# A change to a kernel

A Trainium2 kernel in raw Bass. Each change is traced through the code before it is run; then its result is given, and at the end why.

## The inputs

From the reference program:

~~~python
D_MODEL = 1024
BATCH = 1
SEQ = 1024
DEPTH = 1
DEC_BATCH = 8
DEC_SEQ = 4
PAST_LEN = 4096
PAGE_SIZE = 128
MIX_WIDTH = D_MODEL
N_ATT_HEADS = 4
ATT_HEAD_DIM = MIX_WIDTH // (4 * N_ATT_HEADS)
ATT_V_DIM = 2 * ATT_HEAD_DIM
ATT_WIDTH = N_ATT_HEADS * ATT_V_DIM
QK_WIDTH = N_ATT_HEADS * 2 * ATT_HEAD_DIM
CONV_WIDTH = MIX_WIDTH - ATT_WIDTH
CONV_K = 3
PROJ_WIDTH = 2 * QK_WIDTH + ATT_WIDTH + 3 * CONV_WIDTH
NUM_BUCKETS = 32
MAX_DISTANCE = 128
PEER_HEADS = 8
PEER_N_KEYS = 128
PEER_N_EXPERTS = PEER_N_KEYS * PEER_N_KEYS
PEER_TOPK = 16
PEER_KEY_DIM = 256
PEER_HALF = PEER_KEY_DIM // 2
PEER_BLOCK = 128
QUERY_BLOCK = 128
LN_EPS = 1e-5
DEEPNORM_ALPHA = (2.0 * DEPTH) ** 0.25
DEEPNORM_BETA = (8.0 * DEPTH) ** -0.25
kernel_name = "hybrid_diffattn_shortconv_peer_decode_step"
~~~

The reference program's inputs, by name, type and shape:

~~~text
x_prompt: float32 [1, 1024, 1024]
x_sample: float32 [8, 4, 1024]
cache_k: float32 [1, 320, 128, 4, 2, 64]
cache_v: float32 [1, 320, 128, 4, 128]
state_conv: float32 [1, 8, 2, 512]
page_table: int32 [8, 32]
c_prompt: float32 [1, 1024]
c_sample: float32 [8, 1024]
rel_bias: float32 [32, 4]
w_ada: float32 [1, 1024, 6144]
b_ada: float32 [1, 6144]
w_in: float32 [1, 1024, 3072]
lambda_q1: float32 [1, 64]
lambda_k1: float32 [1, 64]
lambda_q2: float32 [1, 64]
lambda_k2: float32 [1, 64]
subln_w: float32 [1, 128]
conv_w: float32 [1, 3, 512]
w_out: float32 [1, 1024, 1024]
ln1_g: float32 [1, 1024]
ln1_b: float32 [1, 1024]
w_pq: float32 [1, 1024, 2048]
sub_keys: float32 [1, 8, 2, 128, 128]
peer_u: float32 [1, 16384, 1024]
peer_v: float32 [1, 16384, 1024]
ln2_g: float32 [1, 1024]
ln2_b: float32 [1, 1024]
~~~

## The kernel

This version passes the check below. Parts that the changes do not touch are left out, as marked.

~~~python
import math
from contextlib import ExitStack
import numpy as np
import concourse.bass as bass
from concourse import mybir
F32 = mybir.dt.float32
U32 = mybir.dt.uint32
I32 = mybir.dt.int32
ALU = mybir.AluOpType
ACT = mybir.ActivationFunctionType
AX = mybir.AxisListType.X
ds = bass.ds
P = 128
D = 1024
KD = D // P
SEQ = 1024
TILES = SEQ // P
NB, NT = 8, 4
NS = NB * NT
NC = 1 + NB
H, DH, DV = 4, 64, 128
AW = H * DV
PAGES = 32
POOL = 320
# ... lines 25 to 34 left out
BANK = 512
# ... lines 36 to 41 left out
def take(eng, sem, n=1):
    eng.wait_ge(sem, n)
    eng.sem_inc(sem, -n)
class Steps:
    def __init__(self, eng, sem):
        self.eng, self.sem, self.n = eng, sem, 0
# ... lines 48 to 50 left out
    def done(self):
        self.eng.wait_ge(self.sem, self.n)
    def reset(self):
        if self.n:
            self.done()
            self.eng.sem_inc(self.sem, -self.n)
            self.n = 0
    def tell(self, *sems):
        self.done()
        for s in sems:
            self.eng.sem_inc(s, 1)
def flat(ap):
    return ap.rearrange("p a n -> p (a n)")
def over(ap, n):
    return ap.unsqueeze(2).to_broadcast([ap.shape[0], ap.shape[1], n])
def build(nc, A):
    with ExitStack() as top:
# ... lines 68 to 75 left out
        def sbuf(stack, name, shape, dt=F32):
            return stack.enter_context(nc.sbuf_tensor("sb_" + name, shape, dt))
        psum = top.enter_context(nc.psum_tensor("psum", [P, 8, BANK], F32))
# ... lines 79 to 82 left out
        ident = sbuf(top, "ident", [P, P])
# ... lines 84 to 89 left out
        with ExitStack() as mid:
# ... lines 91 to 93 left out
            o_att = sbuf(mid, "o_att", [P, TILES + 1, AW])
            o_convT = sbuf(mid, "o_convT", [P, H, SEQ + NS])
# ... lines 96 to 108 left out
def condition(nc, A, sem, sbuf, psum, mod_dram, ident, sel, ones, modT, lam, eps, **_):
    NBLK, SL = 12, 3
    with ExitStack() as st:
# ... lines 112 to 126 left out
        with nc.Block() as block:
            @block.sync
            def _(sp):
                sp.dma_start(c[0:1, :], A["c_prompt"]).then_inc(consts, 16)
                sp.dma_start(c[1:NC, :], A["c_sample"]).then_inc(consts, 16)
                sp.dma_start(ident[:], A["const_ident"]).then_inc(consts, 16)
# ... lines 133 to 135 left out
                with sp.Fori(0, NBLK // SL) as i:
                    for u in range(SL):
                        take(sp, w_free[u])
                        sp.dma_start(w[:, u], w_v[:, :, ds((i * SL + u) * BANK, BANK)]).then_inc(w_land[u], 16)
                        sp.dma_start(b[:, u, :], A["b_ada"][:, ds((i * SL + u) * BANK, BANK)]).then_inc(w_land[u], 16)
# ... lines 141 to 144 left out
            def _(act):
# ... lines 146 to 148 left out
                nc.scalar.copy(cT[:], psum[:, 2, 0:KD * NC].rearrange("p (k c) -> p k c", k=KD)).then_inc(cT_sbuf, 1)
                with act.Fori(0, NBLK // 6) as i:
                    for n in range(6):
                        take(act, m_psum[n % 2])
                        act.sem_inc(w_free[n % SL], 1)
                        nc.scalar.copy(mod[:, ds((i * 6 + n) * BANK, BANK)], psum[0:NC, n % 2, :]).then_inc(m_free[n % 2], 1)
# ... lines 155 to 212 left out
def project(nc, A, sem, sbuf, psum, ident, modT, qT, kT, v, o_convT, **_):
    with ExitStack() as outer, ExitStack() as st:
# ... lines 215 to 233 left out
        def tiles(eng, body):
            with eng.Fori(0, TILES // 2) as i:
                for u in range(2):
                    body(u, i * 2 + u)
            body(0, None)
        with nc.Block() as block:
            @block.sync
            def _(sp):
                sp.dma_start(w[:, :, 0:2 * AW], w_v[:, :, 0:2 * AW]).then_inc(S["w_land"], 16)
                sp.dma_start(w[:, :, 2 * AW:3 * AW], w_v[:, :, 2 * AW:3 * AW]).then_inc(S["w_land"], 16)
                def body(u, t):
                    take(sp, D2["x_free"][u])
                    if t is None:
                        sp.dma_start(x[0:NS, u, :], xs).then_inc(D2["x_land"][u], 16)
                    else:
                        sp.dma_start(x[:, u, :], flat(x_t[:, ds(t, 1), :])).then_inc(D2["x_land"][u], 16)
# ... lines 250 to 255 left out
                def body(u, t):
                    n = NS if t is None else P
                    take(pe, D2["x_land"][u], 16)
                    take(pe, D2["xT_free"][0])
                    for k in range(KD):
                        ins = nc.tensor.transpose(psum[:, k // 4, (k % 4) * P:(k % 4) * P + n],
                                                  x[0:n, u, k * P:(k + 1) * P], ident[0:n, 0:n])
                    ins.then_inc(D2["xT_ready"][0], 1)
                    take(pe, D2["hT_ready"][u])
                    for j in range(3):
                        take(pe, D2["proj_free"][0])
                        for k in range(KD):
                            ins = nc.tensor.matmul(psum[0:n, 2 + j, :], hTt[:, u, k, 0:n], w[:, k, j * AW:(j + 1) * AW],
                                                   start=(k == 0), stop=(k == KD - 1))
                        ins.then_inc(D2["proj_ready"][0], 1)
                    take(pe, D2["qk_ready"][u])
                    take(pe, D2["qkT_free"][0])
                    for j in range(2 * H):
                        ins = nc.tensor.transpose(psum[:, 5 + j // 4, (j % 4) * P:(j % 4) * P + n],
                                                  qk[0:n, u, j * P:(j + 1) * P], ident[0:n, 0:n])
                    ins.then_inc(D2["qkT_psum"][0], 1)
                tiles(pe, body)
            @block.scalar
            def _(act):
# ... lines 280 to 282 left out
                def body(u, t):
                    n = NS if t is None else P
                    at = SEQ if t is None else t * P
                    for j in range(3):
                        take(act, D2["proj_ready"][0])
                        if j == 0:
                            take(act, D2["stored"][u], 32)
                        if j < 2:
                            step(nc.scalar.copy(qk[0:n, u, j * AW:(j + 1) * AW], psum[0:n, 2 + j, :]))
                        else:
                            step(nc.scalar.copy(vo[0:n, u, :], psum[0:n, 2 + j, :]))
                        step.tell(D2["proj_free"][0])
                        if j == 1:
                            act.sem_inc(D2["qk_ready"][u], 1)
                    if t is None:
                        act.dma_start(ks_out, qk[0:NS, u, AW:2 * AW]).then_inc(D2["stored"][u], 16)
                        act.dma_start(vs_out, vo[0:NS, u, :]).then_inc(D2["stored"][u], 16)
                        step(nc.scalar.copy(v[0:NS, TILES, :], vo[0:NS, u, :]))
                    else:
                        act.dma_start(flat(k_out[:, ds(t, 1), :]), qk[:, u, AW:2 * AW]).then_inc(D2["stored"][u], 16)
                        act.dma_start(flat(v_out[:, ds(t, 1), :]), vo[:, u, :]).then_inc(D2["stored"][u], 16)
                        step(nc.scalar.copy(flat(v[:, ds(t, 1), :]), vo[:, u, :]))
                    take(act, D2["qkT_psum"][0])
                    src = psum[:, 5:7, :].rearrange("p b (h n) -> p b h n", h=H)
                    step(nc.scalar.mul(qT[:, :, ds(at, n)], src[:, 0, :, 0:n], DH ** -0.5))
                    step(nc.scalar.copy(kT[:, :, ds(at, n)], src[:, 1, :, 0:n]))
                    step.tell(D2["qkT_free"][0])
                    step.reset()
# ... lines 311 to 319 left out
                def body(u, t):
                    take(dve, D2["xT_ready"][0])
                    if t is not None:
                        for k in range(KD):
                            src = psum[:, k // 4, (k % 4) * P:(k % 4 + 1) * P]
                            step(nc.vector.tensor_scalar(hTt[:, u, k, :], src, modT[:, 1, k, 0:1], modT[:, 0, k, 0:1],
                                                         ALU.mult, ALU.add))
                        step.tell(D2["hT_ready"][u], D2["xT_free"][0], D2["x_free"][u])
                        step(nc.vector.tensor_copy(hT[:, :, ds(t * P, P)], hTt[:, u]))
                    else:
                        for k in range(KD):
                            src = psum[:, k // 4, (k % 4) * P:(k % 4) * P + NS].rearrange("p (b t) -> p b t", t=NT)
                            dst = hTt[:, u, k, 0:NS].rearrange("p (b t) -> p b t", t=NT)
                            step(nc.vector.tensor_tensor(dst, src, over(modT[:, 1, k, 1:NC], NT), ALU.mult))
                        step.done()
                        for k in range(KD):
                            dst = hTt[:, u, k, 0:NS].rearrange("p (b t) -> p b t", t=NT)
                            step(nc.vector.tensor_tensor(dst, dst, over(modT[:, 0, k, 1:NC], NT), ALU.add))
                        step.tell(D2["hT_ready"][u], D2["xT_free"][0])
                        step(nc.vector.tensor_copy(hT[:, :, SEQ:SEQ + NS], hTt[:, u, :, 0:NS]))
                    step.reset()
                tiles(dve, body)
        st.close()
        conv(nc, A, sem, sbuf, psum, hT, o_convT)
def conv(nc, A, sem, sbuf, psum, hT, o_convT):
    with ExitStack() as st:
# ... lines 346 to 364 left out
        with nc.Block() as block:
            @block.sync
            def _(sp):
# ... lines 368 to 373 left out
                with sp.Fori(0, H) as c:
                    for j in range(3):
                        take(sp, free[j])
                        sp.dma_start(w[:, j], w_v[:, :, ds(c * P + COL[j], P)]).then_inc(land[j], 16)
# ... lines 378 to 400 left out
            def _(act):
                with act.Fori(0, H) as c:
                    for part, (at, n) in enumerate(PARTS):
# ... lines 404 to 408 left out
                        nc.scalar.copy(gc[:, at:at + n], where(part, 0)).then_inc(gc_ready, 1)
            @block.vector
            def _(dve):
# ... lines 412 to 417 left out
                with dve.Fori(0, H) as c:
# ... lines 419 to 444 left out
                    step(nc.vector.tensor_copy(zslast[:, ds(c, 1)].rearrange("p a b r -> p (a b) r"), zs[:, :, NT:NT + 2]))
                    step.reset()
                dve.sem_inc(last_ready, 1)
def prompt_attention(nc, A, sem, sbuf, psum, toep_dram, ident, ones, lam, qT, kT, v, o_att, **_):
    with ExitStack() as st:
# ... lines 450 to 452 left out
        bias = sbuf(st, "bias_now", [P, H, SEQ])
        e = sbuf(st, "scores", [P, 2, 2, SEQ])
        wgt = sbuf(st, "weights", [P, SEQ])
        wT = sbuf(st, "weightsT", [P, TILES, P])
        mx, nmx = sbuf(st, "row_max", [P, 2, 2]), sbuf(st, "neg_max", [P, 2, 2])
        z, rz = sbuf(st, "row_sum", [P, 2, 2]), sbuf(st, "row_scale", [P, 2])
        names = ("staged_pe staged_dve stage_free s_ready s_free e_ready p_ready w_ready w_free wT_psum wT_free wT_ready "
                 "o_ready o_free").split()
        T = {n: sem("at_" + n) for n in names}
        dve_c, act_c, pool_c = sem("at_dve"), sem("at_act"), sem("at_pool")
        def tiles(eng, body):
            for nb in (1, 2):
                with eng.Fori(0, TILES // 2) as i:
                    body(i + (nb - 1) * (TILES // 2), nb)
        with nc.Block() as block:
            @block.gpsimd
            def _(pool):
                step = Steps(pool, pool_c)
                def body(t, nb):
                    take(pool, T["stage_free"])
                    step(nc.gpsimd.tensor_copy(q_now[:], qT[:, :, ds(t * P, P)]))
                    step(nc.gpsimd.tensor_copy(bias[:, :, 0:nb * BANK], strip[:, :, ds(SEQ - t * P, nb * BANK)]))
                    step.tell(T["staged_pe"], T["staged_dve"])
                    step.reset()
                tiles(pool, body)
            @block.tensor
            def _(pe):
# ... lines 480 to 482 left out
                pe.sem_inc(T["o_free"], 1)
                def scores(h, nb):
                    take(pe, T["s_free"])
                    for m in range(2):
                        for b in range(nb):
                            ins = nc.tensor.matmul(psum[:, 2 * m + b, :], q_now[m * DH:(m + 1) * DH, h, :],
                                                   kT[m * DH:(m + 1) * DH, h, b * BANK:(b + 1) * BANK], start=True, stop=True)
                    ins.then_inc(T["s_ready"], 1)
                def values(h, nb):
                    take(pe, T["w_ready"])
                    take(pe, T["wT_free"])
                    for j in range(4 * nb):
                        ins = nc.tensor.transpose(psum[:, 4 + j // 4, (j % 4) * P:(j % 4 + 1) * P],
                                                  wgt[:, j * P:(j + 1) * P], ident[:])
                    ins.then_inc(T["wT_psum"], 1)
                    take(pe, T["wT_ready"])
                    if h == 0:
                        take(pe, T["o_free"])
                    for j in range(4 * nb):
                        ins = nc.tensor.matmul(psum[:, 6, h * DV:(h + 1) * DV], wT[:, j, :], v[:, j, h * DV:(h + 1) * DV],
# ... lines 503 to 505 left out
                def body(t, nb):
                    take(pe, T["staged_pe"])
                    scores(0, nb)
                    for h in range(H):
                        if h + 1 < H:
                            scores(h + 1, nb)
                        values(h, nb)
                tiles(pe, body)
            @block.vector
            def _(dve):
                step = Steps(dve, dve_c)
                dve.sem_inc(T["stage_free"], 1)
                def biased(h, nb):
                    take(dve, T["s_ready"])
                    u = h % 2
                    for m in range(2):
                        step(nc.vector.tensor_tensor_reduce(
                            e[:, u, m, 0:nb * BANK], flat(psum[:, 2 * m:2 * m + nb, :]), bias[:, h, 0:nb * BANK], 1.0, MASKED,
                            ALU.add, ALU.max, mx[:, u, m:m + 1]))
                    step.done()
                    step(nc.vector.tensor_scalar(nmx[:, u, :], mx[:, u, :], -1.0, None, ALU.mult))
# ... lines 527 to 529 left out
                def combined(h, nb):
# ... lines 531 to 534 left out
                    step(nc.vector.tensor_tensor(rz[:, 1:2], rz[:, 1:2], lam[:, 1:2], ALU.mult))
                    step.done()
                    step(nc.vector.tensor_scalar(e[:, u, 1, 0:nb * BANK], e[:, u, 1, 0:nb * BANK], rz[:, 1:2], None, ALU.mult))
                    step.done()
                    take(dve, T["w_free"])
                    step(nc.vector.scalar_tensor_tensor(out=wgt[:, 0:nb * BANK], in0=e[:, u, 0, 0:nb * BANK], scalar=rz[:, 0:1],
                                                        in1=e[:, u, 1, 0:nb * BANK], op0=ALU.mult, op1=ALU.add))
                    step.tell(T["w_ready"])
                def body(t, nb):
                    take(dve, T["staged_dve"])
                    biased(0, nb)
                    for h in range(H):
                        if h + 1 < H:
                            biased(h + 1, nb)
                        combined(h, nb)
                    step.reset()
                tiles(dve, body)
            @block.scalar
            def _(act):
                step = Steps(act, act_c)
                def exps(h, nb):
                    take(act, T["e_ready"])
                    u = h % 2
                    for m in range(2):
                        step(nc.scalar.activation(e[:, u, m, 0:nb * BANK], e[:, u, m, 0:nb * BANK], ACT.Exp,
                                                  bias=nmx[:, u, m:m + 1], accum_out=z[:, u, m:m + 1]))
                    step.tell(T["p_ready"])
                def turned(h, nb):
                    take(act, T["wT_psum"])
                    act.sem_inc(T["w_free"], 1)
                    step(nc.scalar.copy(wT[:, 0:4 * nb, :].rearrange("p j n -> p (j n)"), flat(psum[:, 4:4 + nb, :])))
                    step.tell(T["wT_ready"], T["wT_free"])
                def body(t, nb):
                    exps(0, nb)
                    for h in range(H):
                        if h + 1 < H:
                            exps(h + 1, nb)
                        turned(h, nb)
                    take(act, T["o_ready"])
                    step(nc.scalar.copy(flat(o_att[:, ds(t, 1), :]), psum[:, 6, :]))
                    step.tell(T["o_free"])
                    step.reset()
                tiles(act, body)
def toeplitz(nc, A, sem, sbuf, psum, toep_dram, strip):
    with ExitStack() as st:
# ... lines 580 to 585 left out
        cuts = [(a, min(BANK, TOEP - a)) for a in range(0, TOEP, BANK)]
        with nc.Block() as block:
# ... lines 588 to 600 left out
            def _(pe):
                pe.wait_ge(wide, 1)
                pe.wait_ge(land, 32)
                for h in range(H):
                    if h >= 2:
                        pe.wait_ge(ev, h - 1)
                    for n, (a, w) in enumerate(cuts):
# ... lines 608 to 618 left out
            def _(act):
                for h in range(H):
                    act.wait_ge(ps, h + 1)
                    f = psum[:, 4 * (h % 2):4 * (h % 2) + 4, :].rearrange("p b n -> p (b n)")[:, 0:TOEP]
                    nc.scalar.copy(rows[:, h, :], f).then_inc(ev, 1)
def sample_attention(nc, A, sem, sbuf, psum, ident, lam, qT, kT, v, o_att, **_):
    R = H * 2 * NT
    CH = 4
    NCH = PAGES // CH
    WROW = 2 + AW + NB * R
    with ExitStack() as st:
        pt = sbuf(st, "page_table", [1, NB * PAGES], I32)
        kp = sbuf(st, "k_pages", [P, 2, CH, AW])
        vp = sbuf(st, "v_pages", [P, 2, CH, AW])
        kpT = sbuf(st, "k_pagesT", [P, 2, H, CH * P])
# ... lines 634 to 642 left out
        vb = sbuf(st, "v_new", [NT, NB, AW])
        vb_now = sbuf(st, "v_new_now", [NT, AW])
        sc = sbuf(st, "scores_s", [R, PAST + NT])
        pT = sbuf(st, "probsT", [P, PAGES + 1, R])
# ... lines 647 to 650 left out
        om = sbuf(st, "o_masked", [R, AW])
        zero = sbuf(st, "zeros_s", [R, NS + AW])
        T = {n: sem("sa_" + n) for n in
             ("tab small q_ready bias_psum setup k_free0 k_free1 k_land0 k_land1 v_free0 v_free1 v_land0 v_land1 "
              "kT_act kT_dve kT_done_act kT_done_dve kT_free_act kT_free_dve s_ready s_free s_copied q_now max_ready "
              "exp_ready z_ready pT_psum pT_ready pT_free o_psum om_ready om_free sum_ready").split()}
        dve_c, act_c = sem("sa_dve"), sem("sa_act")
        EXPS, VSLOT = NCH // 2, 3
        def exp_cols(p):
            return slice(p * 2 * BANK, (p + 1) * 2 * BANK + (NT if p == EXPS - 1 else 0))
        def samples(eng, body):
            body(0, None)
            with eng.Fori(0, NB - 1) as i:
                body(i + 1, i)
            body(None, NB - 1)
        with nc.Block() as block:
            @block.sync
            def _(sp):
                sp.dma_start(pt[:], A["page_table"].rearrange("(a b) n -> a (b n)", a=1)).then_inc(T["tab"], 16)
                sp.dma_start(rel[0:BUCKETS, :], A["rel_bias"]).then_inc(T["small"], 16)
                sp.dma_start(hot[:], A["const_tail"]).then_inc(T["small"], 16)
                sp.dma_start(rows[:], A["const_rows"]).then_inc(T["small"], 16)
                for b in range(NB):
                    sp.dma_start(vb[:, b, :], v[b * NT:(b + 1) * NT, TILES, :]).then_inc(T["small"], 16)
                sp.wait_ge(T["tab"], 16)
                cache_k = A["cache_k"][0].rearrange("g p h m d -> g p (h m d)")
                cache_v = A["cache_v"][0].rearrange("g p h d -> g p (h d)")
# ... lines 678 to 687 stand in the diff
                            load(cache_k, kp, "k", b, c)
                        if prev is not None and c >= NCH // 2:
                            for j in range(2):
                                load(cache_v, vp, "v", prev, 2 * (c - NCH // 2) + j)
                samples(sp, body)
            @block.tensor
            def _(pe):
# ... lines 695 to 709 left out
                def turn_keys(c):
                    u = c % 2
                    take(pe, T[f"k_land{u}"], 16 * CH)
                    for h in range(H):
                        who = "act" if h % 2 else "dve"
                        take(pe, T[f"kT_free_{who}"])
                        for g in range(CH):
                            ins = nc.tensor.transpose(psum[:, h, g * P:(g + 1) * P], kp[:, u, g, h * P:(h + 1) * P], ident[:])
# ... lines 718 to 726 left out
                def score_new(b):
                    take(pe, T["s_free"])
                    for h in range(H):
                        ins = nc.tensor.matmul(psum[0:R, 4, 0:NT], q_now[:, h, :], kT[:, h, ds(b * NT + SEQ, NT)],
                                               start=(h == 0), stop=(h == H - 1))
                    ins.then_inc(T["s_ready"], 1)
                def turn_probs(g):
# ... lines 734 to 736 left out
                    for j in range(8 if g < EXPS else 1):
# ... lines 738 to 740 left out
                        ins = nc.tensor.transpose(psum[0:n, 5, col:col + R], ex[:, at:at + n], ident[0:R, 0:R])
                    ins.then_inc(T["pT_psum"], 1)
                def values(c):
                    take(pe, T[f"v_land{c % 2}"], 16 * CH)
                    if c % 2 == 0:
                        take(pe, T["pT_ready"])
                    for g in range(CH):
                        ins = nc.tensor.matmul(psum[0:R, 7, :], pT[:, c * CH + g, :], vp[:, c % 2, g, :],
                                               start=(c == 0 and g == 0), stop=False)
                    ins.then_inc(T[f"v_free{c % 2}"], 1)
                def body(b, prev):
                    if b is not None:
                        take(pe, T["q_now"])
                        turn_keys(0)
                    for c in range(NCH):
                        if b is not None:
                            if c + 1 < NCH:
                                turn_keys(c + 1)
                            score(c)
                        if prev is not None:
                            if 1 <= c <= EXPS + 1:
                                turn_probs(c - 1)
                            if VSLOT <= c < VSLOT + NCH // 2:
                                values(2 * (c - VSLOT))
                                values(2 * (c - VSLOT) + 1)
                            if c == VSLOT + NCH // 2 - 1:
                                take(pe, T["pT_ready"])
                                nc.tensor.matmul(psum[0:R, 7, :], pT[0:NT, PAGES, :], vb_now[:],
                                                 start=False, stop=True).then_inc(T["o_psum"], 1)
                    if b is not None:
                        score_new(b)
                    if prev is not None:
                        take(pe, T["om_ready"])
                        nc.tensor.matmul(psum[0:NS, 6, :], comb[:], om[:], start=False, stop=False,
                                         skip_group_check=True).then_inc(T["om_free"], 1)
# ... lines 776 to 780 left out
            def _(act):
                step = Steps(act, act_c)
                act.wait_ge(T["setup"], 1)
                def copy_keys(c):
                    for h in (1, 3):
# ... lines 786 to 788 left out
                        step(nc.scalar.copy(kpT[:, c % 2, h, :], psum[:, h, :]))
                        step.tell(T["kT_done_act"], T["kT_free_act"])
                def body(b, prev):
                    if b is not None:
                        copy_keys(0)
                    for c in range(NCH):
                        if b is not None and c + 1 < NCH:
                            copy_keys(c + 1)
                        if prev is not None and c < EXPS:
                            if c == 0:
                                take(act, T["max_ready"])
                            s = exp_cols(c)
                            step(nc.scalar.activation(ex[:, s], sc[:, s], ACT.Exp, bias=nmx[:], accum_out=z[:, c:c + 1]))
                            step.tell(*([T["exp_ready"]] + ([T["z_ready"]] if c == EXPS - 1 else [])))
                        if b is not None:
                            take(act, T["s_ready"])
                            step(nc.scalar.activation(sc[:, c * BANK:(c + 1) * BANK], psum[0:R, 4, :], ACT.Identity, bias=far[:]))
                            step.tell(T["s_free"], T["s_copied"])
                    if b is not None:
                        take(act, T["s_ready"])
                        step(nc.scalar.activation(sc[:, PAST:PAST + NT], psum[0:R, 4, 0:NT], ACT.Identity, bias=far[:]))
                        step.tell(T["s_free"], T["s_copied"])
                    step.reset()
                samples(act, body)
                act.wait_ge(T["sum_ready"], 1)
                nc.scalar.copy(o_att[0:NS, TILES, :], psum[0:NS, 6, :]).then_inc(act_c, 1)
                act.wait_ge(act_c, 1)
            @block.vector
            def _(dve):
# ... lines 818 to 827 left out
                for h in range(H):
                    for m in range(2):
                        part = slice(m * DH, (m + 1) * DH)
                        r = h * 2 * NT + m * NT
                        step(nc.vector.tensor_copy(q_all[part, :, h, r:r + NT],
                                                   qT[part, h, SEQ:SEQ + NS].rearrange("p (b t) -> p b t", t=NT)))
# ... lines 834 to 838 left out
                step(nc.vector.tensor_scalar(coef[:], rows[:, 1:2], lam[0:R, 1:2], rows[:, 0:1], ALU.mult, ALU.add))
                step.tell(T["setup"], T["setup"])
                step.reset()
                mask, combs = rows[:, 2:2 + AW], rows[:, 2 + AW:].rearrange("p (b n) -> p b n", b=NB)
# ... lines 843 to 847 left out
                def body(b, prev):
                    if b is not None:
                        step(nc.vector.tensor_copy(q_now[:], q_all[:, ds(b, 1)].rearrange("p a h r -> p (a h) r")))
                        step.tell(T["q_now"])
                        copy_keys(0)
                    if prev is not None:
                        step(nc.vector.tensor_copy(vb_now[:], vb[:, ds(prev, 1), :].rearrange("p a n -> p (a n)")))
                    for c in range(NCH):
                        if b is not None and c + 1 < NCH:
                            copy_keys(c + 1)
                        if b is not None:
                            take(dve, T["s_copied"])
                            if c < NCH - 1:
                                step(nc.vector.tensor_reduce(mxs[:, c:c + 1], sc[:, c * BANK:(c + 1) * BANK], AX, ALU.max))
                        if prev is not None and 1 <= c <= EXPS + 1:
# ... lines 863 to 867 left out
                            else:
                                step(nc.vector.tensor_copy(pT[0:NT, PAGES, :], psum[0:NT, 5, 0:R]))
                            step.tell(T["pT_ready"], T["pT_free"])
                        if prev is not None and c == EXPS + 1:
                            take(dve, T["z_ready"])
                            step(nc.vector.tensor_reduce(rz[:], z[:], AX, ALU.add))
# ... lines 874 to 876 left out
                            step(nc.vector.tensor_tensor(rz[:], rz[:], coef[:], ALU.mult))
                            step.done()
                            take(dve, T["om_free"])
                            step(nc.vector.tensor_scalar(comb[:], combs[:, ds(prev, 1), :].rearrange("p a n -> p (a n)"),
                                                         rz[:], None, ALU.mult))
                    if prev is not None:
                        take(dve, T["o_psum"])
                        step(nc.vector.tensor_tensor(om[:], psum[0:R, 7, :], mask, ALU.mult))
                        step.tell(T["om_ready"])
                    if b is not None:
                        take(dve, T["s_copied"])
                        step(nc.vector.tensor_tensor(sc[:, PAST - P:], sc[:, PAST - P:], tail[:], ALU.add))
                        step.done()
                        step(nc.vector.tensor_reduce(mxs[:, NCH - 1:NCH], sc[:, (NCH - 1) * BANK:], AX, ALU.max))
# ... lines 891 to 893 left out
                        step(nc.vector.tensor_scalar(nmx[:], mx[:], -1.0, None, ALU.mult))
                        step.tell(T["max_ready"])
                    step.reset()
# ... lines 897 to 899 left out
def bcast_rows(nc, psum, bank, lhsT, row_ap):
    for n in range(2):
        ins = nc.tensor.matmul(psum[:, bank + n, :], lhsT, row_ap[:, n * BANK:(n + 1) * BANK], start=True, stop=True)
    return ins
def mix(nc, A, sem, sbuf, psum, x1_dram, h2_dram, mod_dram, gate2, ident, sel, ones, eps, o_att, o_convT, **_):
    with ExitStack() as st:
        w = sbuf(st, "w_out", [P, KD, D])
        mod = sbuf(st, "mod_rest", [NC, 4 * D])
        gate = sbuf(st, "gate1", [P, 2, D])
        sc2, sh2 = sbuf(st, "scale2", [P, 2, D]), sbuf(st, "shift2", [P, 2, D])
        lnr = sbuf(st, "ln1_rows", [1, 2, D])
        lng = sbuf(st, "ln1", [P, 2, D])
# ... lines 912 to 921 stand in the diff
        h2 = sbuf(st, "h2_out", [P, 2, D])
        bn, ag, sd = sbuf(st, "bn1", [P, 2, 6]), sbuf(st, "ag1", [P, 2]), sbuf(st, "sd1", [P, 1])
# ... lines 924 to 929 stand in the diff
        h2_t = h2_dram[0:SEQ, :].rearrange("(t p) d -> p t d", p=P)
# ... lines 931 to 941 stand in the diff
                sp.dma_start(lnr[:, 0, :], A["ln1_g"]).then_inc(T["small"], 16)
                sp.dma_start(lnr[:, 1, :], A["ln1_b"]).then_inc(T["small"], 16)
                sp.dma_start(subr[:], A["subln_w"]).then_inc(T["small"], 16)
                sp.dma_start(mod[:], mod_dram[:, GATE1 * D:]).then_inc(T["small"], 16)
                sp.dma_start(w[:], A["w_out"][0].rearrange("(k p) n -> p k n", p=P)).then_inc(T["w_land"], 16)
                def body(u, t):
                    take(sp, T[f"x_free{u}"])
                    if t is None:
# ... lines 950 to 973 stand in the diff
                for n, (lhsT, row, _) in enumerate(ROWS):
                    if n >= 2:
                        take(pe, T["rows_free"])
                    bcast_rows(nc, psum, 4 + 2 * (n % 2), lhsT, row).then_inc(T["rows_psum"], 1)
# ... lines 978 to 998 stand in the diff
                for n in range(len(ROWS) + 1):
                    take(act, T["rows_psum"])
                    if n < len(ROWS):
                        step(nc.scalar.copy(ROWS[n][2], flat(psum[:, 4 + 2 * (n % 2):6 + 2 * (n % 2), :])))
                    else:
                        step(nc.scalar.mul(sub[:], psum[:, 4, 0:DV], 1.0 - LAM_INIT))
                    step.tell(T["rows_free"])
                step.tell(T["rows_ready"])
# ... lines 1007 to 1020 stand in the diff
                    take(act, T[f"x1_ready{u}"])
                    if t is None:
                        for g in range(P // NS):
                            rows = slice(SEQ + g * NS, SEQ + (g + 1) * NS)
                            act.dma_start(x1_dram[rows, :], x1[0:NS, u, :]).then_inc(T[f"stored{u}"], 16)
                            act.dma_start(h2_dram[rows, :], h2[0:NS, u, :]).then_inc(T[f"stored{u}"], 16)
                    else:
# ... lines 1028 to 1049 stand in the diff
                    step(nc.vector.reciprocal(rt[0:n, :], rt[0:n, :]))
# ... lines 1051 to 1062 stand in the diff
                                                        op0=ALU.mult, op1=ALU.add))
                    step.tell(T[f"x_free{u}"])
                    for c in range(2):
                        step(nc.vector.bn_stats(bn[0:n, c, :], t1[0:n, c * BANK:(c + 1) * BANK]))
                    step.done()
                    step(nc.vector.bn_aggr(ag[0:n, :], bn[0:n].rearrange("p a b -> p (a b)")))
                    step.tell(T["var_ready"])
                    take(dve, T["sd_ready"])
                    step(nc.vector.reciprocal(sd[0:n, :], sd[0:n, :]))
                    step.done()
                    step(nc.vector.tensor_scalar(t1[0:n, :], t1[0:n, :], ag[0:n, 0:1], sd[0:n, :], ALU.subtract, ALU.mult))
                    step.done()
                    step(nc.vector.tensor_tensor(t1[0:n, :], t1[0:n, :], lng[0:n, 0, :], ALU.mult))
                    step.done()
                    take(dve, T[f"stored{u}"], 32)
                    step(nc.vector.tensor_tensor(x1[0:n, u, :], t1[0:n, :], lng[0:n, 1, :], ALU.add))
                    step.done()
                    s = int(t is None)
                    step(nc.vector.tensor_tensor(h2[0:n, u, :], x1[0:n, u, :], sc2[0:n, s, :], ALU.mult))
                    step.done()
# ... lines 1083 to 1089 stand in the diff
    USES = SEL // RING
    with ExitStack() as st:
        w = sbuf(st, "w_pq", [P, KD, HP * P])
        subT = sbuf(st, "sub_keysT", [P, HP, PK])
        ring = sbuf(st, "ring", [P, RING, 2 * D])
        stage = sbuf(st, "index_stage", [P, 4, GROUP], U32)
        e_all = sbuf(st, "experts", [P, TILES + 1, SEL], U32)
        g_all = sbuf(st, "gates", [P, TILES + 1, SEL])
# ... lines 1098 to 1115 left out
        T = {n: sem("pr_" + n) for n in
             ("w_land consts rows_psum rows_free rows_ready sub_psum sub_free setup_pe "
              "hsel_land hsel_free_pe hsel_free_act hsel_now hT_psum hT_ready qp_psum qp_ready qT_psum qT_ready sc_psum sc_ready sc_free "
              "e_ready staged hcur_ready hcur_free dots_ready dots_free diag_ready diag_free f_psum f_free f_ready "
              "gx_ready gx_done g_ready var_ready sd_ready y_ready y_stored xres_land xres_free w_free").split()}
# ... lines 1121 to 1127 left out
        def run(eng, expert, select, finish=lambda t, c: None, tidy=lambda: None):
# ... lines 1129 to 1139 left out
            with eng.Fori(1, TILES - 1) as t:
                beside(t, t - 1, t + 1)
            beside(TILES - 1, TILES - 2, None)
            beside(None, TILES - 1, "none")
# ... lines 1144 to 1146 left out
        def index(t):
            return TILES if t is None else t
        def groups_of(t):
            return GROUPS // COPIES if t is None else GROUPS
        with nc.Block() as block:
            @block.sync
            def _(sp):
# ... lines 1154 to 1159 left out
                def select(t, c):
                    if c == 0:
                        take(sp, T["hsel_free_pe"])
                        take(sp, T["hsel_free_act"])
                        sp.dma_start(h_sel[:], flat(h2_t[:, ds(index(t), 1), :])).then_inc(T["hsel_land"], 16)
                def store(t):
# ... lines 1166 to 1168 left out
                    else:
                        sp.dma_start(flat(y_t[:, ds(t, 1), :]), f[:]).then_inc(T["y_stored"], 16)
                def residual(t):
                    take(sp, T["xres_free"])
                    sp.dma_start(x_res[:], flat(x1_t[:, ds(index(t), 1), :])).then_inc(T["xres_land"], 16)
# ... lines 1174 to 1176 left out
                with sp.Fori(0, TILES - 2) as i:
# ... lines 1178 to 1181 left out
                store(TILES - 2)
                residual(TILES - 1)
                store(TILES - 1)
# ... lines 1185 to 1188 left out
            def _(pool):
                step = Steps(pool, pool_c)
                def expert(t, c):
# ... lines 1192 to 1195 left out
                    for s in range(GROUP):
                        take(pool, slot_free[(c * GROUP + s) % RING])
                        if s == 0:
                            src = e_all[:, ds(index(t), 1), c * GROUP:(c + 1) * GROUP]
                            step(nc.gpsimd.tensor_copy(stage[:, c % 4, :], flat(src)))
# ... lines 1201 to 1205 left out
                run(pool, expert, lambda t, c: None, tidy=step.reset)
            @block.tensor
            def _(pe):
# ... lines 1209 to 1216 left out
                for j in range(HP):
                    ins = nc.tensor.transpose(psum[:, 4 + j // 4, (j % 4) * PK:(j % 4 + 1) * PK], qT[:, j, :], ident[:])
# ... lines 1219 to 1221 left out
                def expert(t, c):
# ... lines 1223 to 1227 left out
                    for s in range(GROUP):
                        take(pe, T["diag_ready"])
                        slot = (c * GROUP + s) % RING
                        for n in range(2):
                            ins = nc.tensor.matmul(psum[:, n, :], diag[:, c % 2, s, :], ring[:, slot, D + n * BANK:D + (n + 1) * BANK],
# ... lines 1233 to 1237 left out
                def select(t, c):
                    if c == 0:
                        take(pe, T["hsel_land"], 16)
                        for k in range(KD):
                            ins = nc.tensor.transpose(psum[:, 2 + k // 4, (k % 4) * P:(k % 4 + 1) * P], h_sel[:, k * P:(k + 1) * P], ident[:])
                        ins.then_inc(T["hT_psum"], 1)
                    elif c <= 8:
# ... lines 1245 to 1247 left out
                        for k in range(4 * half, 4 * half + 4):
                            ins = nc.tensor.matmul(psum[:, 4 + n, :], hT[:, k, :], w[:, k, n * BANK:(n + 1) * BANK],
# ... lines 1250 to 1252 left out
                    elif c in (9, 10):
# ... lines 1254 to 1258 left out
                        for j in range(8):
                            hp = (c - 9) * 8 + j
                            ins = nc.tensor.transpose(psum[:, 2 + j // 4, (j % 4) * P:(j % 4 + 1) * P], sc[:, hp, :], ident[:])
# ... lines 1262 to 1270 left out
            def _(act):
                step = Steps(act, act_c)
                act.wait_ge(T["rows_psum"], 1)
                step(nc.scalar.copy(lng[:, 0], flat(psum[:, 0:2, :])))
                step(nc.scalar.copy(lng[:, 1], flat(psum[:, 2:4, :])))
                step(nc.scalar.copy(subT[:].rearrange("p j n -> p (j n)"), flat(psum[:, 4:8, :])))
                step.tell(T["rows_ready"], T["hsel_free_act"])
                step.reset()
                def expert(t, c):
# ... lines 1280 to 1282 left out
                    if c == 0:
                        take(act, T["hcur_free"])
                        take(act, T["g_ready"])
                        step(nc.scalar.copy(h_cur[:], h_sel[:]))
# ... lines 1287 to 1291 left out
                    for s in range(GROUP):
                        k = c * GROUP + s
                        step(nc.scalar.activation(wgt[:, u, s:s + 1], act_g[:, u, s:s + 1], ACT.Copy,
                                                  scale=g_all[:, ds(index(t), 1), k:k + 1].rearrange("p a b -> p (a b)")))
                    step.done()
                    take(act, T["diag_free"])
                    for s in range(GROUP):
                        nc.scalar.activation(diag[:, u, s, :], (fold if t is None else ident)[:], ACT.Copy,
                                             scale=wgt[:, u, s:s + 1]).then_inc(T["diag_ready"], 1)
                    if c == last:
# ... lines 1302 to 1304 left out
                        step(nc.scalar.copy(f[:], flat(psum[:, 0:2, :])))
                        step.tell(T["f_ready"], T["f_free"])
                def select(t, c):
                    if c == 0:
                        take(act, T["hT_psum"])
                        act.sem_inc(T["hsel_free_pe"], 1)
                        step(nc.scalar.copy(hT[:].rearrange("p k n -> p (k n)"), flat(psum[:, 2:4, :])))
                        step.tell(T["hT_ready"])
                    elif c in (2, 4, 6, 8):
# ... lines 1314 to 1317 left out
                        step(nc.scalar.copy(sc[:, 4 * n:4 * n + 4, :].rearrange("p j n -> p (j n)"), psum[:, 4 + n, :]))
# ... lines 1319 to 1511 left out
~~~

## The check

Each version is built for the chip and then run in the instruction-level simulator with its race detector on. The run must end, and the outputs must be finite and agree with the reference within bounds. A version can fail by a data race, a semaphore race, a deadlock, NaN or inf, wrong values, a read of memory that it has not written, or a refusal by the build. The simulator fills memory that was never written with NaN and refuses most reads of bytes that still belong to an earlier tile.

## Change 1, to the kernel above

~~~diff
--- before.py
+++ after.py
@@ -678,10 +678,11 @@
                 def load(cache, slots, x, b, c):
                     u = c % 2
                     take(sp, T[f"{x}_free{u}"])
-                    with sp.Fori(0, CH) as g:
-                        page = sp.value_load(pt[0:1, ds(g + (b * PAGES + c * CH), 1)], min_val=0, max_val=POOL - 1)
-                        sp.dma_start(slots[:, u, ds(g, 1), :].rearrange("p a n -> p (a n)"),
-                                     cache[ds(page, 1)].rearrange("a p n -> (a p) n")).then_inc(T[f"{x}_land{u}"], 16)
+                    pages = [sp.value_load(pt[0:1, ds(b * PAGES + (c * CH + g), 1)], min_val=0, max_val=POOL - 1)
+                             for g in range(CH)]
+                    for g, page in enumerate(pages):
+                        sp.dma_start(slots[:, u, g, :], cache[ds(page, 1)].rearrange("a p n -> (a p) n"))\
+                            .then_inc(T[f"{x}_land{u}"], 16)
                 def body(b, prev):
                     for c in range(NCH):
                         if b is not None:
@@ -912,10 +913,10 @@
         subr = sbuf(st, "subln_row", [1, DV])
         sub = sbuf(st, "subln", [P, DV])
         x = sbuf(st, "x_res", [P, 2, D])
-        o_now = sbuf(st, "o_now", [P, AW])
-        c_now = sbuf(st, "oc_now", [P, H, P])
-        sq = sbuf(st, "o_sq", [P, AW])
-        oT = sbuf(st, "oT", [P, H, P])
+        o_now = sbuf(st, "o_now", [P, 2, AW])
+        c_now = sbuf(st, "oc_now", [P, 2, H, P])
+        sq = sbuf(st, "o_sq", [P, 2, AW])
+        oT = sbuf(st, "oT", [P, 2, H, P])
         ss, rt = sbuf(st, "ss", [P, H]), sbuf(st, "rt", [P, H])
         t1 = sbuf(st, "t1", [P, D])
         x1 = sbuf(st, "x1_out", [P, 2, D])
@@ -924,6 +925,7 @@
         T = {n: sem("mx_" + n) for n in
              ("w_land small rows_psum rows_free staged o_free x_land0 x_land1 x_free0 x_free1 ss_ready rt_ready on_ready "
               "oT_psum oT_ready mix_psum mix_free var_ready sd_ready rows_ready x1_ready0 x1_ready1 stored0 stored1").split()}
+        TURN = (0, 5)
         dve_c, act_c, pool_c = sem("mx_dve"), sem("mx_act"), sem("mx_pool")
         x_t = A["x_prompt"][0].rearrange("(t p) d -> p t d", p=P)
         x1_t = x1_dram[0:SEQ, :].rearrange("(t p) d -> p t d", p=P)
@@ -931,11 +933,18 @@
         ROWS = [(sel[:, s], mod[:, (kind - GATE1) * D:(kind - GATE1 + 1) * D], dst[:, s])
                 for kind, dst in ((GATE1, gate), (SCALE2, sc2), (SHIFT2, sh2), (GATE2, gate2)) for s in range(2)]
         ROWS += [(ones[0:1, :], lnr[:, j, :], lng[:, j]) for j in range(2)]
-        def tiles(eng, body):
-            with eng.Fori(0, TILES // 2) as i:
+        def tiles(eng, ahead, rest):
+            ahead(0, 0)
+            with eng.Fori(0, TILES // 2 - 1) as i:
                 for u in range(2):
-                    body(u, i * 2 + u)
-            body(0, None)
+                    ahead(1 - u, i * 2 + (u + 1))
+                    rest(u, i * 2 + u)
+            for t in (TILES - 2, TILES - 1):
+                ahead(1 - t % 2, t + 1 if t + 1 < TILES else None)
+                rest(t % 2, t)
+            rest(0, None)
+        def nothing(u, t):
+            pass
         with nc.Block() as block:
             @block.sync
             def _(sp):
@@ -950,24 +959,24 @@
                         sp.dma_start(x[0:NS, u, :], A["x_sample"].rearrange("b t d -> (b t) d")).then_inc(T[f"x_land{u}"], 16)
                     else:
                         sp.dma_start(x[:, u, :], flat(x_t[:, ds(t, 1), :])).then_inc(T[f"x_land{u}"], 16)
-                tiles(sp, body)
+                tiles(sp, nothing, body)
             @block.gpsimd
             def _(pool):
                 step = Steps(pool, pool_c)
                 def body(u, t):
                     take(pool, T["o_free"])
                     if t is None:
-                        step(nc.gpsimd.tensor_copy(o_now[0:NS, :], o_att[0:NS, TILES, :]))
-                        step(nc.gpsimd.tensor_copy(c_now[:, :, 0:NS], o_convT[:, :, SEQ:SEQ + NS]))
+                        step(nc.gpsimd.tensor_copy(o_now[0:NS, u, :], o_att[0:NS, TILES, :]))
+                        step(nc.gpsimd.tensor_copy(c_now[:, u, :, 0:NS], o_convT[:, :, SEQ:SEQ + NS]))
                     else:
-                        step(nc.gpsimd.tensor_copy(o_now[:], flat(o_att[:, ds(t, 1), :])))
-                        step(nc.gpsimd.tensor_copy(c_now[:], o_convT[:, :, ds(t * P, P)]))
+                        step(nc.gpsimd.tensor_copy(o_now[:, u, :], flat(o_att[:, ds(t, 1), :])))
+                        step(nc.gpsimd.tensor_copy(c_now[:, u], o_convT[:, :, ds(t * P, P)]))
                     step.tell(T["staged"])
                     step.reset()
-                tiles(pool, body)
+                tiles(pool, body, nothing)
             @block.tensor
             def _(pe):
-                pe.sem_inc(T["o_free"], 1)
+                pe.sem_inc(T["o_free"], 2)
                 pe.sem_inc(T["x_free0"], 1)
                 pe.sem_inc(T["x_free1"], 1)
                 pe.wait_ge(T["small"], 64)
@@ -978,21 +987,23 @@
                 take(pe, T["rows_free"])
                 nc.tensor.matmul(psum[:, 4, 0:DV], ones[0:1, :], subr[:], start=True, stop=True).then_inc(T["rows_psum"], 1)
                 pe.wait_ge(T["w_land"], 16)
-                def body(u, t):
+                def turn(u, t):
                     n = NS if t is None else P
                     take(pe, T["on_ready"])
                     for h in range(H):
-                        ins = nc.tensor.transpose(psum[:, 0, h * P:h * P + n], sq[0:n, h * P:(h + 1) * P], ident[0:n, 0:n])
+                        ins = nc.tensor.transpose(psum[:, TURN[u], h * P:h * P + n], sq[0:n, u, h * P:(h + 1) * P], ident[0:n, 0:n])
                     ins.then_inc(T["oT_psum"], 1)
+                def product(u, t):
+                    n = NS if t is None else P
                     take(pe, T["mix_free"])
                     take(pe, T["oT_ready"])
                     for k in range(KD):
-                        lhsT = oT[:, k, 0:n] if k < H else c_now[:, k - H, 0:n]
+                        lhsT = oT[:, u, k, 0:n] if k < H else c_now[:, u, k - H, 0:n]
                         for c in range(2):
-                            ins = nc.tensor.matmul(psum[0:n, 1 + c, :], lhsT, w[:, k, c * BANK:(c + 1) * BANK],
+                            ins = nc.tensor.matmul(psum[0:n, 1 + 2 * u + c, :], lhsT, w[:, k, c * BANK:(c + 1) * BANK],
                                                    start=(k == 0), stop=(k == KD - 1))
                     ins.then_inc(T["mix_psum"], 1)
-                tiles(pe, body)
+                tiles(pe, turn, product)
             @block.scalar
             def _(act):
                 step = Steps(act, act_c)
@@ -1007,14 +1018,16 @@
                 act.sem_inc(T["stored0"], 32)
                 act.sem_inc(T["stored1"], 32)
                 step.reset()
-                def body(u, t):
+                def ahead(u, t):
                     n = NS if t is None else P
                     take(act, T["ss_ready"])
                     step(nc.scalar.activation(rt[0:n, :], ss[0:n, :], ACT.Sqrt, bias=eps[0:n, :], scale=1.0 / DV))
                     step.tell(T["rt_ready"])
                     take(act, T["oT_psum"])
-                    step(nc.scalar.copy(oT[:, :, 0:n], psum[:, 0, :].rearrange("p (h n) -> p h n", h=H)[:, :, 0:n]))
+                    step(nc.scalar.copy(oT[:, u, :, 0:n], psum[:, TURN[u], :].rearrange("p (h n) -> p h n", h=H)[:, :, 0:n]))
                     step.tell(T["oT_ready"])
+                def rest(u, t):
+                    n = NS if t is None else P
                     take(act, T["var_ready"])
                     step(nc.scalar.activation(sd[0:n, :], ag[0:n, 1:2], ACT.Sqrt, bias=eps[0:n, :]))
                     step.tell(T["sd_ready"])
@@ -1028,22 +1041,22 @@
                         act.dma_start(flat(x1_t[:, ds(t, 1), :]), x1[:, u, :]).then_inc(T[f"stored{u}"], 16)
                         act.dma_start(flat(h2_t[:, ds(t, 1), :]), h2[:, u, :]).then_inc(T[f"stored{u}"], 16)
                     step.reset()
-                tiles(act, body)
+                tiles(act, ahead, rest)
                 act.wait_ge(T["stored0"], 32 * (P // NS))
                 act.wait_ge(T["stored1"], 32)
             @block.vector
             def _(dve):
                 step = Steps(dve, dve_c)
-                dve.sem_inc(T["mix_free"], 1)
+                dve.sem_inc(T["mix_free"], 2)
                 dve.wait_ge(T["rows_ready"], 1)
                 step(nc.vector.tensor_scalar(sc2[:], sc2[:], 1.0, None, ALU.add))
                 step.reset()
-                def body(u, t):
+                def ahead(u, t):
                     n = NS if t is None else P
                     take(dve, T["staged"])
                     for h in range(H):
-                        o = o_now[0:n, h * DV:(h + 1) * DV]
-                        step(nc.vector.tensor_tensor_reduce(sq[0:n, h * DV:(h + 1) * DV], o, o, 1.0, 0.0, ALU.mult, ALU.add,
+                        o = o_now[0:n, u, h * DV:(h + 1) * DV]
+                        step(nc.vector.tensor_tensor_reduce(sq[0:n, u, h * DV:(h + 1) * DV], o, o, 1.0, 0.0, ALU.mult, ALU.add,
                                                             ss[0:n, h:h + 1]))
                     step.tell(T["ss_ready"])
                     take(dve, T["rt_ready"])
@@ -1051,12 +1064,14 @@
                     step.done()
                     for h in range(H):
                         s = slice(h * DV, (h + 1) * DV)
-                        step(nc.vector.scalar_tensor_tensor(out=sq[0:n, s], in0=o_now[0:n, s], scalar=rt[0:n, h:h + 1],
+                        step(nc.vector.scalar_tensor_tensor(out=sq[0:n, u, s], in0=o_now[0:n, u, s], scalar=rt[0:n, h:h + 1],
                                                             in1=sub[0:n, :], op0=ALU.mult, op1=ALU.mult))
                     step.tell(T["on_ready"])
+                def rest(u, t):
+                    n = NS if t is None else P
                     take(dve, T["mix_psum"])
                     dve.sem_inc(T["o_free"], 1)
-                    step(nc.vector.tensor_tensor(t1[0:n, :], flat(psum[0:n, 1:3, :]), gate[0:n, int(t is None), :], ALU.mult))
+                    step(nc.vector.tensor_tensor(t1[0:n, :], flat(psum[0:n, 1 + 2 * u:3 + 2 * u, :]), gate[0:n, int(t is None), :], ALU.mult))
                     step.tell(T["mix_free"])
                     take(dve, T[f"x_land{u}"], 16)
                     step(nc.vector.scalar_tensor_tensor(out=t1[0:n, :], in0=x[0:n, u, :], scalar=ALPHA, in1=t1[0:n, :],
@@ -1083,7 +1098,7 @@
                     step(nc.vector.tensor_tensor(h2[0:n, u, :], h2[0:n, u, :], sh2[0:n, s, :], ALU.add))
                     step.tell(T[f"x1_ready{u}"])
                     step.reset()
-                tiles(dve, body)
+                tiles(dve, ahead, rest)
 def peer(nc, A, sem, sbuf, psum, x1_dram, h2_dram, ident, ones, eps, gate2, **_):
     GROUPS = SEL // GROUP
     COPIES = P // NS
~~~

### Trace

1. Diff inventory.
 - `load` (SP): the `Fori(0, CH)` becomes four `value_load`s and then four DMAs. It touches `pt`, slots `kp`/`vp`, `k_land*`, `v_land*`.
 - Buffers `o_now`, `c_now`, `sq`, `oT` gain a dimension of 2.
 - `TURN = (0, 5)` sets the banks for the transposes.
 - `tiles(eng, ahead, rest)` runs `ahead` one tile before `rest`. `nothing` is a no-op.
 - SP passes `nothing, body`; Pool passes `body, nothing` with the `u` index.
 - PE: `o_free` starts at 2. `body` splits into `turn` (bank 0 or 5) and `product` (banks 1+2u, 2+2u).
 - ACT: `body` splits into `ahead` (`rt`, `oT`) and `rest` (`sd`, stores).
 - DVE: `mix_free` starts at 2. `body` splits into `ahead` (`ss`, `sq`) and `rest` (`t1`, `x1`, `h2`).

2. Page loads. The old index is g + (b*32 + c*4) and the new one is b*32 + (c*4+g), which is equal. For b=1, c=7, g=3 both give 63. Each DMA moves one page into `slots[:, u, g, :]` and adds 16, so a chunk adds 64. PE takes `16 * CH` = 64. The slot is still guarded by one `take` of `{x}_free{u}`. The four page values are read before the four DMAs, and nothing writes `pt` after `tab` is waited. This closes.

3. Tile schedule. Before the loop: `ahead(0, 0)`. `Fori(0, 3)` trip i does ahead(1, 2i+1), rest(0, 2i), ahead(0, 2i+2), rest(1, 2i+1).
 - Trip 0: a1 r0 a2 r1. Trip 1: a3 r2 a4 r3. Trip 2: a5 r4 a6 r5.
 - Tail: t=6 gives ahead(1, 7), rest(0, 6). t=7 gives ahead(0, None), rest(1, 7). Then rest(0, None).
 Every tile gets one `ahead` and one `rest` with matching slots.

4. Does Pool overwrite a slot still in use? `o_free` starts at 2, so Pool stages tiles 0 and 1. Tile 2 needs the increment in DVE's rest(0), which follows `take(dve, T["mix_psum"])`. That signal is on PE's last product(0) matmul, after which `c_now[:, 0]` is unread. DVE's own reads of `o_now[:, 0]` ended before `on_ready`. Closed by the `mix_psum` take.

5. PSUM banks. The row setup uses banks 4 to 7, while the new tile work uses 3, 4 and 5 as well. Can turn(1) hit bank 5, or product(1) bank 4, while ACT copies rows? DVE executes `dve.wait_ge(T["rows_ready"], 1)` before any `ahead`, and `rows_ready` is told after all 11 copies are done. Both PE writes sit behind an `on_ready`. Closed. For reuse of bank 0 by turn(2), PE has already taken `oT_ready` of tile 0 in product(0). For banks 1 and 2 at product(2), the initial credit of 2 is spent by products 0 and 1, so DVE's `mix_free` from rest(0) is required.

6. Slots of `sq` and `oT`. DVE ahead(2) rewrites `sq[:, 0]` after rest(0) took `mix_psum`, and turn(0) precedes product(0). ACT ahead(2) rewrites `oT[:, 0]` after `oT_psum` of turn(2), which is issued after product(0). The Trainium skill's tensor engine page says matmuls start and complete in program order, so those reads are over.

7. Single `ss` and `rt`. DVE writes `ss` of tile 1 after taking `rt_ready` of tile 0, so ACT has read it. ACT writes `rt` of tile 1 after `ss_ready` of tile 1, which DVE tells after its tile 0 reads finished at `step.tell(T["on_ready"])`. Both close. `ag` and `sd` stay inside `rest`, handed over by `var_ready` and `sd_ready`.

8. Step counters. `Steps.n` is a Python number, and `done` emits `wait_ge(self.sem, self.n)` with its value at build time. A `Fori` body is written out once, so the waits that `done` emits in it are constants on every trip. Is `n` at loop entry equal to `n` at the end of the body? The old `body` ended with `step.reset()`, which gave 0 both times. Now `step.reset()` stands only at the end of `rest`, while `ahead(0, 0)` stands in front of the loop.

9. DVE by numbers. Setup ends in `step.reset()`, so n=0. `ahead(0, 0)` issues 4 `tensor_tensor_reduce`, 1 `reciprocal` and 4 `scalar_tensor_tensor`, giving n=9 and semaphore 9. No reset follows. Inside the loop, the first half's `ahead` is built with n starting at 9. After its 4 reduces n=13, so `step.tell(T["ss_ready"])` emits `wait_ge(mx_dve, 13)`.
 - Trip 0: the semaphore is 9+4=13 and the wait passes. `rest` ends with a reset that subtracts the whole n, leaving 0. The second half starts from 0 and ends at 0.
 - Trip 1: the semaphore starts at 0. Tile 3's 4 reduces raise it to 4. The same instruction still waits for 13.
 Nothing else increments `mx_dve`, and DVE issues no later step until this wait passes. It stays at 4.

10. Could the left-out lines 48 to 50 of `Steps` repair this? They hold the call method that attaches the increment and raises `n`. `done`, `reset` and `tell` are printed in full, and no printed line lowers `n` between `ahead(0, 0)` and the `Fori`. Pool is unaffected because its `body` resets itself. `samples` also calls a body before its loop, but that body ends in `step.reset()`.

11. Who waits on the stuck DVE? ACT takes `ss_ready` of tile 3 and never gets it. ACT also carries n=2 from its own `ahead(0, 0)`. For its first step in trip 1 its `rt_ready` wait would be for 3 with the semaphore at 1, so it would stall independently. PE turn(3) waits for `on_ready`, Pool soon lacks `o_free`, and SP lacks `x_free`. The block cannot end.

12. Remaining places. The new operands keep the partition in dimension 0. Each PSUM output stays in one bank, and GpSimd copies only SBUF. The four buffers grow by 2 KiB each per partition. The handshakes in steps 4 to 7 hold, so no race precedes the stall on the printed code. The forecast is a hang in `mix` at trip 1 of the DVE loop, at the `wait_ge` of 13 before `ss_ready`. It is certain on every schedule, because the constant exceeds every count the semaphore can reach there.

Verdict before the run: it deadlocks (chance of passing: 3 in 100).

### Result

The version deadlocked.

~~~text
DeadlockException: Deadlock detected!
simulate(): machine quiescent with 5 timeline(s) still parked — deadlock:
  Core 0: DVE waits for an instruction of its own.
  The program has branches, so an instruction said to be still to come may never run.
  Core 0: DVE is stuck at I-6447 (EventSemaphore, just before kernel.py:1063): mx_dve (Sem124) is 4 and must be >= 13. DVE I-17707 (ISA, kernel.py:1059) adds 1 on each pass of its loop, and DVE is stuck in that loop at I-6447; 90 more instructions would add to it.
  Core 0: PE is stuck at I-6090 (EventSemaphore, just before kernel.py:994): mx_on_ready (Sem112) is 0 and must be >= 1. DVE I-6457 (EventSemaphore, just before kernel.py:1074) adds 1 on each pass of its loop, and DVE is stuck in that loop at I-6447; 3 more instructions would add to it.
  Core 0: PL is stuck at I-5993 (EventSemaphore, just before kernel.py:972): mx_o_free (Sem105) is 0 and must be >= 1. DVE I-6460 (EventSemaphore, just before kernel.py:1074) adds 1 on each pass of its loop, and DVE is stuck in that loop at I-6447; 4 more instructions would add to it.
  Core 0: SP is stuck at I-5925 (EventSemaphore, just before kernel.py:961): mx_x_free0 (Sem108) is 0 and must be >= 1. DVE I-6468 (EventSemaphore, just before kernel.py:1081) adds 1 on each pass of its loop, and DVE is stuck in that loop at I-6447; 2 more instructions would add to it.
  ... the rest is left out
~~~

## Trying a fix

Steps 8 and 9 found it: DVE's line shows mx_dve at 4 against a constant 13, the 9 left by `ahead(0, 0)` plus 4 reduces. Step 11's carry of 2 on ACT is the same slip. Both `ahead` functions must end at zero.

~~~diff
--- before.py
+++ after.py
@@ -1027,4 +1027,5 @@
                     step(nc.scalar.copy(oT[:, u, :, 0:n], psum[:, TURN[u], :].rearrange("p (h n) -> p h n", h=H)[:, :, 0:n]))
                     step.tell(T["oT_ready"])
+                    step.reset()
                 def rest(u, t):
                     n = NS if t is None else P
@@ -1068,4 +1069,5 @@
                                                             in1=sub[0:n, :], op0=ALU.mult, op1=ALU.mult))
                     step.tell(T["on_ready"])
+                    step.reset()
                 def rest(u, t):
                     n = NS if t is None else P
~~~

With both resets, every `ahead` and every `rest` starts and ends with n=0, so the constants built into the loop hold on trips 0 to 2 and in the tail. Each reset waits for all counted steps before it subtracts them, and the handshakes are unchanged. The remaining risk is a race that the stall hid in the two-slot buffers or PSUM banks; the recount of the credits of `o_free` and `mix_free` finds none. Chance of passing: 92 in 100.

The patched version passed the check.

The run confirms that the block ends and outputs pass with both resets; the patched version was not run on a chip. The patch cures the fault and gives up nothing: `step.tell` already waits for the same count, so each reset adds only that wait again and a subtraction. That both `ahead` functions must end at zero is stricter than the fault requires: by the code's arithmetic, on DVE and on ACT, one `step.reset()` between `ahead(0, 0)` and the `Fori` would also make the counts at loop entry and at the end of the body equal. That form was not run. Neither hunk was tested alone, so the need for the ACT reset rests on the code's arithmetic. The code shows no further place to mend: Pool's `body` resets itself.

## Why change 1 failed

A `Fori` body is emitted once with build-time constants, so `Steps.n` must be equal at loop entry and at the end of the body. The rule comes from the code and the message. Before the change no step stood between the last reset and the loop, and `body` ended in its own. A chip would hang too: the Trainium skill's page on debugging hangs lists unsatisfiable semaphore waits as a cause. This was not run on a chip.

The trace in hindsight. The forecast before the first run was right. Steps 8 and 9 decided it, and their numbers recount correctly and match the message. Step 10 describes left-out lines 48 to 50, which is an assumption; the reported count after four reduces fits it. Step 11's separate ACT stall follows from the code, but the printed message does not show ACT; the patched version removes it with its own reset. The pass also supports steps 4 to 7, since the patched version keeps the same slots, banks and handshakes.

To carry over. When part of a loop body is peeled in front of a runtime loop, check that every build-time step count has the same value at loop entry as at the end of the body. Do this for each engine that uses such a counter.
